# A change to a kernel

A Trainium2 kernel in raw Bass. Each change is traced through the code before it is run; then its result is given, and at the end why.

## The inputs

From the reference program:

~~~python
D_MODEL = 2048
BATCH = 1
SEQ = 256
DEPTH = 1
D_MIX = D_MODEL
SB_HEAD_DIM = 64
SB_WIDTH = D_MIX // 4
SB_HEADS = SB_WIDTH // SB_HEAD_DIM
SSM_WIDTH = D_MIX // 4
SSM_GROUP_CH = 16
SSM_GROUPS = SSM_WIDTH // SSM_GROUP_CH
SSM_STATE = 64
DIFF_WIDTH = D_MIX - SB_WIDTH - SSM_WIDTH
DIFF_HEAD_DIM = 64
DIFF_V_DIM = 2 * DIFF_HEAD_DIM
DIFF_HEADS = DIFF_WIDTH // DIFF_V_DIM
IN_COLS = 3 * SB_WIDTH + SSM_WIDTH + 3 * DIFF_WIDTH
N_GROUPS = 4
EXPERTS_PER_GROUP = 8
N_EXPERTS = N_GROUPS * EXPERTS_PER_GROUP
TOP_K_IN_GROUP = 2
D_EXPERT = D_MODEL // 4
Q_BLOCK = 128
EPS = 1e-6
kernel_name = 'hybrid_sb_s5_diffattn_hmoe'
~~~

The reference program's inputs, by name, type and shape:

~~~text
x: float32 [1, 256, 2048]
norm_mix_g: float32 [1, 2048]
w_in: float32 [1, 2048, 5120]
sb_norm_g: float32 [1, 512]
ssm_lam_re: float32 [1, 32, 64]
ssm_lam_im: float32 [1, 32, 64]
ssm_b_re: float32 [1, 32, 64, 16]
ssm_b_im: float32 [1, 32, 64, 16]
ssm_c_re: float32 [1, 32, 16, 64]
ssm_c_im: float32 [1, 32, 16, 64]
ssm_d: float32 [1, 32, 16]
ssm_log_dt: float32 [1, 32]
ssm_w_glu: float32 [1, 512, 512]
ssm_b_glu: float32 [1, 512]
ssm_norm_g: float32 [1, 512]
diff_lq1: float32 [1, 64]
diff_lk1: float32 [1, 64]
diff_lq2: float32 [1, 64]
diff_lk2: float32 [1, 64]
diff_subln_g: float32 [1, 128]
w_out: float32 [1, 2048, 2048]
norm_ffn_g: float32 [1, 2048]
router_group_w: float32 [1, 2048, 4]
router_group_b: float32 [1, 4]
router_expert_w: float32 [1, 4, 2048, 8]
router_expert_b: float32 [1, 4, 8]
expert_w1: float32 [1, 32, 2048, 512]
expert_w3: float32 [1, 32, 2048, 512]
expert_w2: float32 [1, 32, 512, 2048]
final_norm_g: float32 [2048]
~~~

## The kernel

This version passes the check below. Parts that the changes do not touch are left out, as marked.

~~~python
import concourse.bass as bass
from concourse import mybir
from contextlib import ExitStack
import math
D = 2048
T = 256
P = 128
TB = T // P
DC = D // P
SBW = D // 4
SBH = SBW // 64
SSW = D // 4
SG, SN, SC = SSW // 16, 64, 16
ST = SG * SN // P
# ... lines 15 to 24 left out
UW = 4096
SLOTS_A = 2
SLOTS_B = 6
# ... lines 28 to 32 left out
BLOCKS = ([("u", 0, 3 * SBW)] + [("sbq", 0, 0), ("sbk", 0, SBW), ("sbv", 0, 2 * SBW)]
          + [(k, i, 3 * SBW + SSW + o * (D - SBW - SSW) + 512 * i)
             for i in range(2) for o, k in enumerate(("dfq", "dfk", "dfv"))])
NB = len(BLOCKS)
OUT_UNITS = [[(8 * half + c, o) for c in range(8)] for o, half in ((0, 0), (1, 0))]
OUT_UNITS += [[(8 + c, o) for c in range(4) for o in (0, 1)], [(c, 2) for c in range(8)],
              [(12 + c, o) for c in range(4) for o in (0, 1)]]
OUT_UNITS += [[(8 * half + c, o) for c in range(8)] for o, half in ((2, 1), (3, 0), (3, 1))]
UNITS_A = 2 * NB + len(OUT_UNITS)
ROWS = 8 * UNITS_A
BUFS = 4
def rows_done(part):
# ... lines 45 to 56 stand in the diff
          rg_w, rg_b, re_w, re_b, e_w1, e_w3, e_w2, final_g, out):
    F = mybir.dt.float32
    BF = mybir.dt.bfloat16
    I32 = mybir.dt.int32
    ALU = mybir.AluOpType
    ACT = mybir.ActivationFunctionType
    AX = mybir.AxisListType.X
    ds = bass.ds
    ctx = ExitStack()
    with ctx:
        def sb(name, shape, dt=F):
            return ctx.enter_context(nc.sbuf_tensor(name, shape, dt))
        def sem(name):
            return ctx.enter_context(nc.semaphore(name))
        ring4_at = -(-nc.sbuf_base // 32) * 32
        ring4 = sb("ring4", [P, 4 * UW])
        reg_e = sb("reg_e", [P, 2 * UW])
        reg_x = sb("reg_x", [P, TB * D])
        reg_t_at = -(-nc.sbuf_base // 32) * 32
        reg_t = sb("reg_t", [P, DC * T])
        reg_y_at = -(-nc.sbuf_base // 32) * 32
# ... lines 78 to 83 stand in the diff
        reg_s = sb("reg_s", [P, 4096])
        reg_d_at = -(-nc.sbuf_base // 32) * 32
        reg_d = sb("reg_d", [P, 8192])
        selT = nc.alloc_sbuf_tensor_at("selT", [P, T], R, offset=reg_y_at + 4 * 3584)
        y_hi_t = nc.alloc_sbuf_tensor_at("y_hi_t", [P, D], R, offset=reg_d_at + 4 * 4096)
        y_lo_t = nc.alloc_sbuf_tensor_at("y_lo_t", [P, D], R, offset=reg_d_at + 4 * 6144)
        def slot(s):
            return ring4[:, s * UW:(s + 1) * UW] if s < 4 else reg_e[:, (s - 4) * UW:(s - 3) * UW]
# ... lines 92 to 95 left out
        def unit(s):
            return slot(s).rearrange("p (c n) -> p c n", n=512)
# ... lines 98 to 151 left out
        prow = sb("prow", [DC, 4, P])
        pcol = sb("pcol", [P, 64])
        g_mix, g_ffn = pcol[:, 0:16], pcol[:, 16:32]
        g_sb, g_ssm, b_gl, d_sk = (pcol[:, 32 + 4 * i:36 + 4 * i] for i in range(4))
        g_df = pcol[:, 48:49]
        spar = reg_s[0:ST, 1024:1024 + 3 * P].rearrange("p (k n) -> p k n", n=P)
        sw = sb("sw", [P, 24, ST])
        scol = sw[:, 19:24, :]
        pw = sb("pw", [P, 4, ST])
        dt2 = sb("dt2", [ST, 2])
        ki = sb("ki", [P, ST], I32)
        crT = sb("crT", [P, 2, ST, 32])
# ... lines 164 to 167 left out
        rw = sb("rw", [P, DC, 4 + NE])
        rbias = sb("rbias", [P, 4 + NE])
        g_rows = sb("g_rows", [P, DC])
        g_slot = lamv[:, 3, 0:QE]
        psb = [ctx.enter_context(nc.psum_tensor(f"ps{i}", [P, 512], F)) for i in range(8)]
        pj, at = psb[0:4], psb[4:8]
        def out_bank(o, b):
            return (pj[b], pj[2 + b], at[2 + b], pj[b])[o]
        ring_in = [sem(f"ring_in{i}") for i in range(SLOTS_B)]
        row_hi = sem("row_hi")
        row_lo = sem("row_lo")
        row_used = sem("row_used")
# ... lines 180 to 193 left out
        cst = sem("cst")
        b_zero = sem("b_zero")
        gchain = sem("gchain")
        vchain = sem("vchain")
        achain = sem("achain")
        xsum = sem("xsum")
        xnorm_v = sem("xnorm_v")
# ... lines 201 to 206 stand in the diff
        pT_evac = sem("pT_evac")
        sp_done = sem("sp_done")
        sp_read = sem("sp_read")
        sT_done = sem("sT_done")
        bT_done = sem("bT_done")
        bT_evac = sem("bT_evac")
        cT_done = sem("cT_done")
# ... lines 214 to 324 left out
        def x_piece(u):
            return xt[:, u % 2, :].rearrange("p (q c) -> p c q", c=DC)[:, 8 * (u // 2):8 * (u // 2) + 8, :]
# ... lines 327 to 337 left out
        def _(sp):
            for b in range(TB):
                sp.dma_start(xt[:, b, :], x_v[:, b, :]).then_inc(x_in[b], 16)
            sp.dma_start(spar[:, 0, :], lam_re.rearrange("l (j h) n -> (l j) (h n)", h=2)).then_inc(lam_in, 16)
            sp.dma_start(spar[:, 1, :], lam_im.rearrange("l (j h) n -> (l j) (h n)", h=2)).then_inc(lam_in, 16)
            sp.dma_start(dt2[:, :], log_dt.rearrange("l (j h) -> (l j) h", h=2)).then_inc(lam_in, 16)
            sp.dma_start(prow[:, 0, :], norm_mix_g.rearrange("l (c p) -> (l c) p", p=P)).then_inc(par_in, 16)
            sp.dma_start(prow[:, 1, :], norm_ffn_g.rearrange("l (c p) -> (l c) p", p=P)).then_inc(par_in, 16)
            for i, r in enumerate((sb_norm_g, ssm_norm_g, b_glu)):
                sp.dma_start(prow[4 * i:4 * i + 4, 2, :], r.rearrange("l (c p) -> (l c) p", p=P)).then_inc(par_in, 16)
            sp.dma_start(prow[12:16, 2, :], ssm_d.rearrange("l (q g) c -> (l q) (g c)", q=4)).then_inc(par_in, 16)
            sp.dma_start(prow[0:1, 3, :], subln_g).then_inc(par_in, 16)
            def later_parameters():
                for k, (cn, c) in enumerate(((cnat, c_re), (cnat2, c_im))):
                    cv = c.rearrange("l (q g) c n -> (l g c) q n", q=4)
                    for d in range(2):
                        sp.dma_start(cn[:, :, d, :], cv).then_inc(c_in, 16)
                for i, r in enumerate((lq1, lk1, lq2, lk2)):
                    sp.dma_start(lamv[:, i, :], r.broadcast_to([P, 64])).then_inc(lq_in, 16)
                for k in range(NG):
                    sp.dma_start(rw[:, :, NG + EPG * k:NG + EPG * (k + 1)],
                                 re_w[:, k].rearrange("l (c p) e -> p (l c) e", p=P)).then_inc(rw_in, 16)
                sp.dma_start(rw[:, :, 0:NG], rg_w.rearrange("l (c p) e -> p (l c) e", p=P)).then_inc(rw_in, 16)
                sp.dma_start(g_rows[:, :], norm_ffn_g.rearrange("l (p c) -> p (l c)", p=P)).then_inc(gr_in, 16)
                sp.dma_start(rbias[:, 0:NG], rg_b.broadcast_to([P, NG])).then_inc(rw_in, 16)
                sp.dma_start(rbias[:, NG:], re_b.rearrange("l g e -> l (g e)").broadcast_to([P, NE])).then_inc(rw_in, 16)
            for n in range(UNITS_A):
                s = n % SLOTS_A
                if n < 2 * NB:
                    c0 = BLOCKS[n // 2][2]
                    src = w_in_u[:, 8 * (n % 2):8 * (n % 2) + 8, c0:c0 + 512]
                else:
# ... lines 370 to 376 stand in the diff
                if n == 12:
                    sp.wait_ge(bu_done, ST)
                    for b in range(TB):
                        sp.dma_start(xt[:, b, :], x_v[:, b, :]).then_inc(x2_in, 16)
            def item(n_, e):
                for k in range(6):
                    s = slot_of(k)
                    sp.wait_ge(slot_free, n_ * 6 + k + 1)
                    w = (w1_v, w3_v, w2_v)[k // 2]
                    src = w[:, ds(e, 1), k % 2, :, :]
                    sp.dma_start(unit(s) if k < 4 else unit2(s), src.rearrange("p e c n -> p (e c) n")).then_inc(ring_in[s], 16)
            with sp.Fori(0, NE) as e:
                item(e, e)
            sp.wait_ge(rk_ready, 2)
            extra = sp.value_load(n_extra[0:1, 0:1], min_val=0, max_val=EXTRA - 1)
            with sp.If(extra > 0):
                with sp.Fori(0, extra) as x_:
                    item(x_ + NE, sp.value_load(ids[0:1, ds(x_, 1)], min_val=0, max_val=NE - 1))
            for k in range(2 * TB):
                sp.wait_ge(f_out, k + 1)
                w = slice(D // 2 * (k % 2), D // 2 * (k % 2) + D // 2)
                sp.dma_start(out_v[:, k // 2, w], xt[:, k // 2, w]).then_inc(f_st, 16)
            sp.wait_ge(f_st, 16 * 2 * TB)
        @block.gpsimd
        def _(g):
# ... lines 402 to 406 left out
            G = nc.gpsimd
            link(G.memset(ident[:], 0.0))
            pick_ident = G.affine_select(out=ident[:, :], in_=ident[:, :], compare_op=ALU.not_equal, fill=1.0, base=0,
                                         pattern=[[-1, P]], channel_multiplier=1)
            pick_ident.then_inc(cst, 1)
            for t, val in ((ones, 1.0), (tri_neg, -1.0), (ones_neg, -1.0), (ident_b, 0.0), (ones_b, 1.0),
                           (before_b, 1.0), (mask_b, 0.0), (smask_b, 0.0), (stack2, 0.0), (rowm, 1.0), (cmask, 1.0)):
                last = G.memset(t[:], val)
            link(last)
            def pick(t, pattern, base, cm, op, fill):
                return G.affine_select(out=t, in_=t, compare_op=op, fill=fill, base=base, pattern=pattern,
# ... lines 418 to 429 left out
            link(G.iota(iota_i, [[1, SLOT]], base=0, channel_multiplier=0))
            G.tensor_copy(iota_s[:, :], iota_i).then_inc(cst, 1)
            G.memset(bnat[:, :, :, :], 0.0).then_inc(b_zero, 1)
            g.wait_ge(b_zero, 1)
            for k, b in enumerate((b_re, b_im)):
                bv = b.rearrange("l (j h) n c -> (l h) n j c", h=2)
                for h in range(2):
# ... lines 437 to 462 stand in the diff
                G.tensor_tensor(piece(hr1, u), piece(hn, u), piece(hi, u), ALU.subtract).then_inc(h_r1, 1)
            def h_low(u):
                g.wait_ge(h_mid, u + 1)
                G.tensor_tensor(piece(lo, u), piece(hr1, u), piece(mid, u), ALU.subtract).then_inc(h_lo, 1)
            for u in range(2):
                h_rest(u)
# ... lines 469 to 471 left out
        def _(a):
            A = nc.scalar
            cp = ACT.Copy
            half = D // 2
            a.wait_ge(x_in[0], 16)
            A.activation(xn[:, 0, :], xt[:, 0, :], ACT.Square, accum_out=rmsc[:, 0:1]).then_inc(xsum, 1)
            a.wait_ge(x_in[1], 16)
            A.activation(xn[:, 1, 0:half], xt[:, 1, 0:half], ACT.Square, accum_out=rmsc[:, 14:15]).then_inc(xsum, 1)
            a.wait_ge(rstd_s, 1)
            A.activation(rmsc[:, 4:6], rmsc[:, 2:4], ACT.Sqrt).then_inc(achain, 1)
            a.wait_ge(rstd_s, 2)
# ... lines 483 to 508 stand in the diff
                a.wait_ge(row_used, 16 * (n_ + 1))
                for k in range(2):
                    src = pj[2 * (n_ % 2) + k]
                    if kind == "u":
                        last = A.activation(uT[:, 2 * k:2 * k + 2, :], v3(src[:, :], T), cp)
                    elif kind in ("sbq", "dfq"):
                        q = sq if kind == "sbq" else dq
                        last = A.activation(q[:, 4 * i + 2 * k:4 * i + 2 * k + 2, :], v3(src[:, :], T), cp, scale=QSCALE)
                    elif kind == "sbk":
                        for h in range(2):
                            rows = slice(64 * h, 64 * h + 64)
                            last = A.activation(sk[rows, 4 * k + h:4 * k + h + 3:2, :], v3(src[rows, :], T), cp)
                    elif kind == "dfk":
                        for h in range(2):
                            rows = slice(64 * h, 64 * h + 64)
                            last = A.activation(dk[rows, 4 * i + 2 * k:4 * i + 2 * k + 2, h, :], v3(src[rows, :], T), cp)
                    elif kind == "sbv":
                        last = A.activation(sv[:, k, :], src[:, :], cp)
                    else:
                        last = A.activation(dv[:, k, 512 * i:512 * i + 512], src[:, :], cp)
                last.then_inc(pj_evac, 1)
            evac(0)
            for n_ in range(8):
                k, q = n_ // 4, n_ % 4
                highs(rows_done(P_BT + n_))
                a.wait_ge(bT_done, n_ + 1)
                a.wait_ge(xnorm, 2)
                a.wait_ge(xnorm_v, 2)
                for i in range(4):
# ... lines 538 to 545 stand in the diff
            for q in range(4):
                a.wait_ge(sy_evac, q + 1)
                A.activation(uT[:, q, :], uT[:, q, :], ACT.Gelu_apprx_tanh).then_inc(gelu_s, 1)
            evac(4)
            highs(rows_done(P_GLU))
            for q in range(4):
                a.wait_ge(glu_done, 2 * (q // 2) + 2)
# ... lines 553 to 556 left out
            highs(rows_done(P_SB))
            a.wait_ge(nsum, 1)
            A.activation(rstd_t, at[2][:, 0:T], ACT.Sqrt, scale=1.0 / SSW, bias=lam_s[:, 6:7]).then_inc(nrt, 1)
            for hp in range(SBH // 2):
                p = P_SB + 3 * hp
                highs(rows_done(p))
                a.wait_ge(z_done, hp + 1)
                for k in range(2):
                    A.activation(sp_a[:, k, :], at[k][:, 0:384], ACT.Abs).then_inc(z_abs, 1)
                a.wait_ge(z_abs, 6 * hp + 2)
                if hp == 0:
                    a.wait_ge(nrt, 1)
                A.activation(sp_e[:, :, :], sp_a[:, :, :], ACT.Exp, scale=-1.0).then_inc(z_abs, 2)
                a.wait_ge(z_abs, 6 * hp + 4)
                A.activation(sp_a[:, :, :], sp_e[:, :, :], ACT.Ln, bias=1.0).then_inc(z_abs, 2)
                highs(rows_done(p + 2))
                a.wait_ge(z_cum, hp + 1)
                if hp:
                    a.wait_ge(sbo_done, hp)
                for k in range(2):
                    last = A.activation(sb_w[:, k, :], at[k][:, 0:384], ACT.Exp)
                last.then_inc(z_w, 1)
# ... lines 579 to 585 stand in the diff
            a.wait_ge(ny, 1)
            a.wait_ge(sbo_evac, SBH // 2)
            A.activation(nrm_sq[:, :, :], yT[:, 0:4, :], ACT.Square).then_inc(nsq, 1)
            highs(rows_done(P_SBN))
            a.wait_ge(nsum, 2)
            A.activation(rstd_t, at[3][:, 0:T], ACT.Sqrt, scale=1.0 / SBW, bias=lam_s[:, 6:7]).then_inc(nrt, 1)
            a.wait_ge(lam_sum, 1)
# ... lines 593 to 605 left out
            def df_copy(h):
                a.wait_ge(d_pv, h + 1)
                A.activation(yT[:, 8 + h, :], at[3][:, (h % 2) * T:(h % 2) * T + T], cp).then_inc(d_y, 1)
# ... lines 609 to 611 left out
            def df_roots(k):
                a.wait_ge(nsum, 3 + k)
                a.wait_ge(ny, 2 + k)
                for i in range(2):
                    last = A.activation(df_rt[:, 512 * i:512 * i + 512], at[i][:, :], ACT.Sqrt, scale=1.0 / P, bias=lam_s[:, 6:7])
                last.then_inc(nrt, 1)
            def y_high(k):
                if k == 0:
                    a.wait_ge(row_used, 16 * NB)
                a.wait_ge(ny, (2, 1, 3, 4)[k])
                A.activation(act_hi[:, 4 * k:4 * k + 4, :], yT[:, 4 * k:4 * k + 4, :], cp).then_inc(y_hi, 1)
            for h in range(4):
                highs(rows_done(P_DF + 3 * h))
# ... lines 625 to 631 stand in the diff
            highs(rows_done(P_DFN))
            df_roots(0)
            y_high(0)
            evac(9)
            y_high(1)
            for h in range(4, DFH):
                highs(rows_out(0) + 4 * (h - 4))
                df_exp(h)
                highs(rows_out(0) + 4 * (h - 3))
                df_copy(h)
                if h == 6:
                    y_high(2)
            df_squares(1)
            highs(rows_out(2) + 2)
            df_roots(1)
            highs(rows_out(3) + 2)
            y_high(3)
            def h_squares(k):
                a.wait_ge(h_add, TB * (k + 1))
                w = slice(512 * k, 512 * k + 512)
                for b in range(TB):
                    last = A.activation(hr1[:, b, w], xt[:, b, w], ACT.Square, accum_out=fin[:, 4 * b + k:4 * b + k + 1])
                last.then_inc(h_sq, 1)
            def h_evac(n_):
                a.wait_ge(tr_done, DC // 2 + n_ + 1)
                for k in range(2):
                    c = 2 * n_ + k
                    last = A.activation(h_T[:, c, :], pj[2 + n_ % 2][:, k * T:(k + 1) * T], cp, scale=g_ffn[:, c:c + 1])
                last.then_inc(tr_evac, 1)
            highs(rows_out(5))
            h_squares(0)
            h_squares(1)
            highs(rows_out(6))
# ... lines 665 to 667 left out
            highs(rows_out(6) + 4)
            h_evac(2)
            h_evac(3)
            highs(rows_out(7))
            h_evac(4)
            h_evac(5)
            highs(rows_out(8))
# ... lines 675 to 679 left out
            def h_high(u):
                if u < 2:
                    A.activation(piece(hn, u), x_piece(u), cp, scale=rmsc[:, 10 + u % 2:11 + u % 2]).then_inc(hn_s, 1)
                A.activation(piece(hi, u), x_piece(u), cp, scale=rmsc[:, 10 + u % 2:11 + u % 2]).then_inc(h_hi, 1)
            def h_middle(u):
                a.wait_ge(h_r1 if u < 2 else h_r1_v, u % 2 + 1)
                A.activation(piece(mid, u), piece(hr1, u), cp).then_inc(h_mid, 1)
# ... lines 687 to 698 left out
            def a_up(n_):
                a.wait_ge(slot_free, used(n_, 2))
                a.wait_ge(e_hT, n_ + 1)
                A.activation(a1, psb[0][:, :], cp).then_inc(e_a1, 1)
            def a_down(i_, n_, q):
                a.wait_ge(slot_free, used(n_, 6))
                a.wait_ge(e_comb, i_ * 8 + 1)
                for k in range(4):
                    A.activation(y_hi_t[64 * q:64 * q + 64, 512 * k:512 * k + 512],
                                 psb[3 + k // 2][64 * (k % 2):64 * (k % 2) + 64, :], cp).then_inc(e_yhi, 1)
# ... lines 709 to 721 left out
            for b in range(TB):
# ... lines 723 to 730 left out
        def _(v):
# ... lines 732 to 738 left out
            def exp_rows(dst, src, k, f, t, kint):
# ... lines 740 to 742 left out
                link(V.tensor_scalar(k, t, MAGIC, -126.0, ALU.subtract, ALU.max))
# ... lines 744 to 761 left out
            v.wait_ge(rstd_s, 2)
            for i in range(2):
                w = slice(half * i, half * i + half)
                V.tensor_scalar(xn[:, 1, w], xt[:, 1, w], rmsc[:, 7:8], None, ALU.mult).then_inc(xnorm_v, 1)
            v.wait_ge(lam_in, 16 * 3)
            V.tensor_copy(spar[:, 2, :].rearrange("p (h n) -> p h n", h=2),
                          dt2[:, :].unsqueeze(2).broadcast_to([ST, 2, 64])).then_inc(sp_done, 1)
# ... lines 769 to 780 stand in the diff
            v.wait_ge(sp_read, 1)
            R = lambda i: sw[:, i, :]
            exp_rows(R(16), R(2), R(5), R(6), R(7), ki[:, :])
            link(V.tensor_tensor(R(2), R(0), R(16), ALU.mult))
            link(V.tensor_tensor(R(3), R(1), R(16), ALU.mult))
            exp_rows(R(4), R(2), R(5), R(6), R(7), ki[:, :])
            link(V.tensor_scalar(R(5), R(3), 1.0 / (2 * math.pi), MAGIC, ALU.mult, ALU.add))
            link(V.tensor_scalar(R(5), R(5), MAGIC, None, ALU.subtract))
# ... lines 789 to 813 left out
            link(V.tensor_scalar(R(10), R(10), 1.0, None, ALU.subtract))
# ... lines 815 to 820 left out
            link(V.tensor_tensor(R(16), R(16), R(17), ALU.subtract))
# ... lines 822 to 824 left out
            fre = scol[:, 3, :].unsqueeze(2).broadcast_to([P, ST, 32])
            fim = scol[:, 4, :].unsqueeze(2).broadcast_to([P, ST, 32])
# ... lines 827 to 830 left out
            for o, (f0, f1, op, sg) in enumerate(((fre, fim, ALU.subtract, 1.0), (fim, fre, ALU.add, -1.0))):
# ... lines 832 to 842 left out
            while w_ < T:
                pr = pw[:, 0, :].unsqueeze(2).broadcast_to([P, ST, w_])
                pi = pw[:, 1, :].unsqueeze(2).broadcast_to([P, ST, w_])
                er, ei = ph[:, 0, :, 0:w_], ph[:, 1, :, 0:w_]
                t1 = reg_d[:, 0:2048].rearrange("p (j t) -> p j t", j=ST)[:, :, 0:w_]
                t2 = reg_d[:, 2048:4096].rearrange("p (j t) -> p j t", j=ST)[:, :, 0:w_]
                V.tensor_tensor(t1, er, pr, ALU.mult)
                link(V.tensor_tensor(t2, ei, pi, ALU.mult))
                link(V.tensor_tensor(ph[:, 0, :, w_:2 * w_], t1, t2, ALU.subtract))
# ... lines 852 to 855 left out
                if w_ < T:
# ... lines 857 to 859 left out
                    link(V.tensor_tensor(pw[:, 0, :], pw[:, 2, :], pw[:, 3, :], ALU.subtract))
            def ph_b(k, j):
                return ph[:, k, j, :].unsqueeze(1).broadcast_to([P, 2, T])
            def s_tile(j):
# ... lines 864 to 868 left out
                V.tensor_tensor(vv[:, 0, :], ab[:, 0, 0, :], ab[:, 1, 1, :], ALU.subtract)
# ... lines 870 to 882 left out
                V.tensor_tensor(st[:, 1, :], df[:, 0, 1, :], df[:, 1, 0, :], ALU.subtract).then_inc(s_state, 1)
# ... lines 884 to 887 left out
            for j in range(ST):
# ... lines 889 to 909 left out
            for hp in range(SBH // 2):
                v.wait_ge(z_abs, 6 * hp + 6)
                if hp:
                    v.wait_ge(z_cum, hp)
# ... lines 914 to 918 left out
            link(V.tensor_tensor(lam_s[:, 4:5], lam_s[:, 2:3], lam_s[:, 3:4], ALU.subtract))
# ... lines 920 to 934 left out
            def df_diff(h):
# ... lines 936 to 943 left out
                V.scalar_tensor_tensor(df_a[:, 0:P], df_p0[:, 0:P], ri[:, 0:1], df_t[:, 0:P], ALU.mult, ALU.subtract)
                V.scalar_tensor_tensor(df_a[:, P:3 * P], df_p1[:, 0:T], ri[:, 2:3], df_t[:, P:3 * P],
                                       ALU.mult, ALU.subtract).then_inc(d_a, 1)
# ... lines 947 to 955 left out
            def y_low(k):
                v.wait_ge(y_hi, k + 1)
                w = slice(4 * k, 4 * k + 4)
                V.tensor_tensor(act_lo[:, w, :], yT[:, w, :], act_hi[:, w, :], ALU.subtract).then_inc(y_lo, 1)
# ... lines 960 to 973 left out
            v.wait_ge(x2_in, 16 * TB)
            for k in range(4):
                v.wait_ge(row_used, rows_out((5, 5, 6, 8)[k]))
                for b in range(TB):
                    w = slice(512 * k, 512 * k + 512)
                    V.tensor_tensor(xt[:, b, w], out_bank(k, b)[:, :], xt[:, b, w], ALU.add).then_inc(h_add, 1)
            v.wait_ge(tr_done, DC)
            for k in range(2):
                c = DC - 2 + k
                last = V.tensor_scalar(h_T[:, c, :], pj[3][:, k * T:(k + 1) * T], g_ffn[:, c:c + 1], None, ALU.mult)
            last.then_inc(tr_evac, 1)
# ... lines 985 to 993 left out
            for b in range(TB):
# ... lines 995 to 997 left out
            def along(ap, w):
                return ap.broadcast_to([P, TB, w])
            def first_hit(dst, src, mx, w):
                link(V.reduce_max(mx, src, axis=AX))
                link(V.tensor_tensor(r_tp[:, :, 0:w], src, along(mx, w), ALU.is_ge))
                link(V.tensor_tensor(r_tp[:, :, 0:w], r_tp[:, :, 0:w], r_desc[:, 0:w].unsqueeze(1).broadcast_to([P, TB, w]), ALU.mult))
                link(V.reduce_max(r_mx, r_tp[:, :, 0:w], axis=AX))
                link(V.tensor_tensor(dst, r_tp[:, :, 0:w], along(r_mx, w), ALU.is_equal))
            o4 = [P, TB, NG, EPG]
# ... lines 1007 to 1010 left out
            V.tensor_tensor(r_xg[:, :, 0:NG], lg[:, :, 0:NG], along(r_gm, NG), ALU.subtract)
# ... lines 1012 to 1016 left out
            V.tensor_tensor(r_xg[:, :, NG:NG + 1], r_m2, r_m1, ALU.subtract).then_inc(rt_m, 1)
# ... lines 1018 to 1025 left out
            V.tensor_scalar(pos, pos, 1.0, None, ALU.subtract).then_inc(rk_ready, 1)
            v.wait_ge(rk_ready, 1)
            def extra_items():
# ... lines 1029 to 1032 left out
                link(V.tensor_tensor(x_c, x_e, x_n, ALU.subtract))
                V.tensor_copy(n_extra, x_e[:, NE - 1:NE])
                o8, o9 = [P, EXTRA, NE], [P, TB, EXTRA, NE]
# ... lines 1036 to 1043 left out
                link(V.tensor_scalar(x_c, x_c, 1.0, float(SLOT), ALU.subtract, ALU.mult))
                link(V.tensor_tensor(x_q[:, :, :], pos, x_c.unsqueeze(1).broadcast_to([P, TB, NE]), ALU.add))
# ... lines 1046 to 1048 left out
                V.scalar_tensor_tensor(posx[:, :, NE:], iota_s[:, 0:EXTRA].unsqueeze(1).broadcast_to([P, TB, EXTRA]), -float(SLOT),
# ... lines 1050 to 1056 left out
            gfb = g_rows[:, :].unsqueeze(2).broadcast_to([P, DC, P])
            def select_slots(i_, n0, nq):
                ob3 = [P, nq, SLOT]
                for b in range(TB):
# ... lines 1061 to 1063 left out
            def select_weights(i_, n0, nq):
                ob3 = [P, nq, SLOT]
                v.wait_ge(e_sel, i_ + 1)
                for b in range(TB):
# ... lines 1068 to 1071 left out
            def h_low(u):
                v.wait_ge(h_mid, u + 1)
                V.tensor_tensor(piece(lo, u), piece(hr1, u), piece(mid, u), ALU.subtract).then_inc(h_lo_v, 1)
            def h_rest(u):
                v.wait_ge(h_hi, u + 1)
                V.scalar_tensor_tensor(piece(hr1, u), x_piece(u), rmsc[:, 10 + u % 2:11 + u % 2], piece(hi, u),
                                       ALU.mult, ALU.subtract).then_inc(h_r1_v, 1)
# ... lines 1079 to 1109 left out
            def v_down(n_, q):
                for k in range(4):
                    v.wait_ge(e_yhi, n_ * 4 + k + 1)
                    w = slice(512 * k, 512 * k + 512)
                    last = V.tensor_tensor(y_lo_t[64 * q:64 * q + 64, w], psb[3 + k // 2][64 * (k % 2):64 * (k % 2) + 64, :],
                                           y_hi_t[64 * q:64 * q + 64, w], ALU.subtract)
# ... lines 1116 to 1161 left out
            for b in range(TB):
# ... lines 1163 to 1171 left out
        @block.tensor
        def _(pe):
            M = nc.tensor.matmul
            TR = nc.tensor.transpose
            pe.wait_ge(cst, 1)
            for m in range(DC // 2):
                if m % 4 == 0:
# ... lines 1179 to 1185 stand in the diff
                        last = TR(pj[m % 4][:, k2 * T + b * P:k2 * T + b * P + P], xn[:, b, c * P:(c + 1) * P], ident[:, :])
                last.then_inc(tr_done, 1)
                if m == 1:
                    pe.wait_ge(par_in, 16 * 7)
                    for i in range(3):
                        TR(at[0][:, 16 * i:16 * i + 16], prow[:, i, :], ident[0:16, 0:16])
                    TR(at[0][:, 48:49], prow[0:1, 3, :], ident[0:1, 0:1]).then_inc(pT_done, 1)
# ... lines 1193 to 1203 left out
                k, q = n_ // 4, n_ % 4
                TR(at[2 + n_ % 2][:, 0:P], bnat[:, k, 4 * q:4 * q + 4, :].rearrange("p a c -> p (a c)"), ident[:, :]).then_inc(bT_done, 1)
            def c_transpose(k):
                if k == 0:
                    pe.wait_ge(c_in, 16 * 4)
                    pe.wait_ge(pT_evac, 1)
                    pe.wait_ge(sp_read, 1)
# ... lines 1211 to 1217 stand in the diff
                return last
# ... lines 1219 to 1226 stand in the diff
                if part % 8 == 0:
# ... lines 1228 to 1239 stand in the diff
                            last = products(banks[b][:, :], [t[:, b * P:(b + 1) * P] for t in x_], w, cc == 0, cc == DC - 1)
                    else:
                        for ct in range(4):
                            last = products(banks[ct // 2][:, (ct % 2) * T:(ct % 2) * T + T], [t[:, ct * P:(ct + 1) * P] for t in w], x_,
                                            cc == 0 and ct % 2 == 0, cc == DC - 1)
                    last.then_inc(row_used, 1)
            def s_in(j):
# ... lines 1247 to 1252 left out
                for k in range(2):
                    last = M(at[j % 2][:, k * T:(k + 1) * T], bpad[:, k, j, :], uT[:, j // 4, :], start=True, stop=True)
                last.then_inc(bu_done, 1)
            def s_y(j):
# ... lines 1257 to 1261 left out
                M(o, crT[:, 0, j, :], s_s[j % 2][:, 0, :], start=True, stop=False)
                last = M(o, crT[:, 1, j, :], s_s[j % 2][:, 1, :], start=False, stop=True)
                last.then_inc(sy_used, 1)
            def glu():
                pe.wait_ge(glu_in, 16)
                pe.wait_ge(gelu_s, 4)
                for co in range(4):
                    for c in range(4):
                        last = M(at[co // 2][:, (co % 2) * T:(co % 2) * T + T], glu_w[:, c, co * P:(co + 1) * P], uT[:, c, :],
                                 start=c == 0, stop=c == 3)
                    last.then_inc(glu_done, 1)
            def sums4(n_, bank):
                pe.wait_ge(nsq, n_)
                for q in range(4):
                    last = M(bank[:, 0:T], ones[:, :], nrm_sq[:, q, :], start=q == 0, stop=q == 3)
                last.then_inc(nsum, 1)
            def sb_scores(hp):
                if hp == 0:
                    pe.wait_ge(pj_evac, 4)
                    pe.wait_ge(glu_sig, 4)
                else:
                    pe.wait_ge(z_w, hp)
                for k in range(2):
                    h = 2 * hp + k
                    z = at[k]
                    M(z[:, 0:T], sk[:, h, 0:P], sq[:, hp, :], start=True, stop=True, skip_group_check=True)
                    M(z[:, T:T + P], sk[:, h, P:T], sq[:, hp, P:T], start=False, stop=True, skip_group_check=True)
                    M(z[:, 0:P], ident_b[:, :], smask_b[:, :], start=False, stop=True, skip_group_check=True)
                    last = M(z[:, T:T + P], ident_b[:, :], smask_b[:, :], start=False, stop=True, skip_group_check=True)
                last.then_inc(z_done, 1)
            def sb_cum(hp):
                pe.wait_ge(z_sp, hp + 1)
                for k in range(2):
                    z = at[k]
                    M(z[:, 0:T], tri_neg[:, :], sp_t[:, k, 0:T], start=False, stop=True, skip_group_check=True)
                    M(z[:, P:T], ones_neg[:, :], sp_t[:, k, T:T + P], start=False, stop=True, skip_group_check=True)
                    last = M(z[:, T:T + P], tri_neg[:, :], sp_t[:, k, T:T + P], start=False, stop=True, skip_group_check=True)
                last.then_inc(z_cum, 1)
            def sb_out(hp):
                pe.wait_ge(z_w, hp + 1)
                if hp:
                    pe.wait_ge(sbo_evac, hp)
                else:
                    pe.wait_ge(nrt, 1)
                for k in range(2):
                    h = 2 * hp + k
                    o = at[2][64 * k:64 * k + 64, :]
                    M(o[:, 0:T], sv[:, 0, 64 * h:64 * h + 64], sb_w[:, k, 0:T], start=True, stop=True)
                    last = M(o[:, P:T], sv[:, 1, 64 * h:64 * h + 64], sb_w[:, k, T:T + P], start=False, stop=True, skip_group_check=True)
                last.then_inc(sbo_done, 1)
            def df_scores(h):
# ... lines 1313 to 1315 left out
                if h == 4:
                    pe.wait_ge(pj_evac, NB - 1)
# ... lines 1318 to 1320 left out
                M(at[0][:, 0:2 * P], dq[:, h, 0:P], dk[:, h, :, 0:P], start=True, stop=False)
                M(at[0][:, 0:2 * P], ident_b[:, :], mask_b[:, :, :], start=False, stop=True)
                M(at[1][:, :], dq[:, h, P:T], dk[:, h, :, :], start=True, stop=True)
                M(at[1][:, :].rearrange("p (r k) -> p r k", r=2)[:, :, P:T], ident_b[:, :], mask_b[:, :, :],
                  start=False, stop=True, skip_group_check=True).then_inc(d_sc, 1)
# ... lines 1326 to 1332 left out
            def df_out(h):
                pe.wait_ge(d_aT, h + 1)
                if h == 4:
                    pe.wait_ge(pj_evac, NB)
# ... lines 1337 to 1339 left out
                M(o, dv[:, 0, h * P:(h + 1) * P], df_aT[:, 0:T], start=True, stop=True)
                M(o[:, P:T], dv[:, 1, h * P:(h + 1) * P], df_aT[:, T:T + P], start=False, stop=True,
                  skip_group_check=True).then_inc(d_pv, 1)
            def df_sums(k):
                pe.wait_ge(nsq, 3 + k)
                pe.wait_ge(d_exp, 4 * k + 4)
                for i in range(2):
                    last = M(at[i][:, :], ones[:, :], df_sq[:, 512 * i:512 * i + 512], start=True, stop=True)
                last.then_inc(nsum, 1)
            steps = [[] for _i in range(8 * NB)]
# ... lines 1350 to 1353 left out
            for k in range(ST + 2):
                if k < ST:
                    steps[S_STEP[k]].append((s_in, k))
                if k >= 2:
                    steps[S_STEP[k]].append((s_y, k - 2))
            steps[P_GLU].append((glu,))
            steps[P_SB].append((sums4, 1, at[2]))
            for hp in range(SBH // 2):
                p = P_SB + 3 * hp
                steps[p].append((sb_scores, hp))
                steps[p + 2].append((sb_cum, hp))
                steps[p + 3].append((sb_out, hp))
            steps[P_SBN].append((sums4, 2, at[3]))
            for h in range(4):
                p = P_DF + 3 * h
# ... lines 1369 to 1372 left out
            for part in range(8 * NB):
# ... lines 1374 to 1376 left out
            def out_rows(n_, which=range(8)):
                for i in which:
                    cc, o = OUT_UNITS[n_][i]
                    if cc == 0:
                        pe.wait_ge(*((pj_evac, NB - 1), (pj_evac, NB), (d_y, DFH), (h_add, 2))[o])
                    w = next_row()
                    pe.wait_ge(y_lo, cc // 4 + 1)
                    if n_ >= len(OUT_UNITS) - SLOTS_A and i == 7:
                        pe.sem_inc(slot_free, 1)
                    for b in range(TB):
                        last = products(out_bank(o, b)[:, :], [t[:, cc, b * P:(b + 1) * P] for t in (act_hi, act_lo)], w,
                                        cc == 0, cc == DC - 1)
                    last.then_inc(row_used, 1)
# ... lines 1390 to 1397 left out
            df_sums(1)
            out_rows(2, range(2, 8))
            out_rows(3)
            pe.wait_ge(ny, 4)
            pe.sem_inc(slot_free, 2)
            def h_transpose(k):
# ... lines 1404 to 1417 stand in the diff
                    for b in range(TB):
                        last = M(at[0][:, 36 * b:36 * b + 36], h_T[:, c, b * P:(b + 1) * P], rw[:, c, :],
                                 start=c == 0 and b == 0, stop=c == DC - 1, skip_group_check=True)
                if k == 3:
                    last.then_inc(rt_done, 1)
            out_rows(4)
# ... lines 1424 to 1432 left out
            pe.wait_ge(row_used, ROWS)
# ... lines 1434 to 1438 left out
            M(at[1][:, 0:NE], before_b[:, :], selb[:, 0, :], start=True, stop=True)
            M(at[1][:, NE:2 * NE], before_b[:, :], selb[:, 1, :], start=True, stop=False)
            M(at[1][:, NE:2 * NE], ones_b[:, :], selb[:, 0, :], start=False, stop=True)
            M(at[2][:, 0:NE], ones_b[:, :], selb[:, 0, :], start=True, stop=False)
            M(at[2][:, 0:NE], ones_b[:, :], selb[:, 1, :], start=False, stop=True).then_inc(rk_done, 1)
            pe.sem_inc(e_hT, 1)
            pe.sem_inc(e_comb, 1)
            def landed(n_, k):
                s = slot_of(k)
                base = 16 * (UNITS_A // SLOTS_A) if s < SLOTS_A else 0
                pe.wait_ge(ring_in[s], n_ * 16 + base + 16)
                return s
            def gather(i_, ns, first=False):
                pe.wait_ge(e_sel, i_ + 1)
                for c in range(DC):
# ... lines 1454 to 1460 left out
                    for part in (hi, mid, lo):
                        for b in range(TB):
                            last = M(psb[bank][:, (c % 4) * P:(c % 4) * P + ns], part[:, b, c * P:(c + 1) * P],
# ... lines 1464 to 1467 left out
            def gates(i_, nq):
                pe.wait_ge(e_selw, i_ + 1)
                for q in range(nq):
                    for b in range(TB):
                        for k in range(2):
                            last = M(psb[7][64 * k:64 * k + 64, q:q + 1], selW[:, b, q, :], ones[:, 0:1],
                                     start=b == 0 and q == 0, stop=b == 1, skip_group_check=True)
                last.then_inc(e_gs, 1)
            def up(n_, q, m, halves):
                for half in halves:
                    s = landed(n_, 2 * m + half)
                    for c in range(8):
                        cc = 8 * half + c
                        i = c % 2
                        last = M(psb[m][64 * i:64 * i + 64, :], xeT[:, cc, 64 * q:64 * q + 64], unit(s)[:, c, :],
                                 start=cc < 2, stop=cc >= DC - 2)
                    last.then_inc(slot_free, 1)
            def turn(n_):
                for m, (ready, src) in enumerate(((e_a1, a1), (e_a3, a3))):
                    pe.wait_ge(ready, n_ + 1)
                    for f in range(EC):
                        last = M(psb[2][:, 256 * m + 64 * f:256 * m + 64 * f + 64], src[:, f * P:(f + 1) * P], stack2[:, :],
                                 start=True, stop=True)
                last.then_inc(e_hT, 1)
            def down(n_):
                pe.wait_ge(e_h, n_ + 2)
                for half in range(2):
                    s = landed(n_, 4 + half)
                    for f in range(2):
                        for i in range(4):
                            last = M(psb[3 + i // 2][64 * (i % 2):64 * (i % 2) + 64, :], hT[:, 2 * half + f, :],
# ... lines 1499 to 1501 left out
            def combine(i_, ks):
                for k in ks:
# ... lines 1504 to 1507 left out
                    M(psb[6 + k % 2][:, :], selT[:, b * P:b * P + P], y_hi_t[:, w], start=True, stop=False)
                    M(psb[6 + k % 2][:, :], selT[:, b * P:b * P + P], y_lo_t[:, w], start=False, stop=True).then_inc(e_comb, 1)
            def slots_to_rows(i_):
                pe.wait_ge(e_gev, i_ * 4 + 4)
                for b in range(TB):
                    last = M(psb[5][:, b * P:b * P + P], selS[:, b, :, :].rearrange("p q s -> p (q s)"), ident_b[:, :],
# ... lines 1514 to 1583 left out
~~~

## The check

Each version is built for the chip and then run in the instruction-level simulator with its race detector on. The run must end, and the outputs must be finite and agree with the reference within bounds. A version can fail by a data race, a semaphore race, a deadlock, NaN or inf, wrong values, a read of memory that it has not written, or a refusal by the build. The simulator fills memory that was never written with NaN and refuses most reads of bytes that still belong to an earlier tile.

## Change 1, to the kernel above

~~~diff
--- before.py
+++ after.py
@@ -45,12 +45,14 @@
     return 2 * (part + 1)
 def rows_out(n):
     return 8 * (2 * NB + n)
+NAT = 5
+R0 = 16 * NAT
 P_BT = 8
-S_STEP = [20 + 3 * k // 2 for k in range(ST + 2)]
-P_GLU = S_STEP[-1] + 3
+S_STEP = [16 + 5 * k // 4 for k in range(ST + 2)]
+P_GLU = S_STEP[-1] + 4
 P_SB = P_GLU + 2
 P_SBN = P_SB + 3 * (SBH // 2) + 1
-P_DF = P_SBN + 1
+P_DF = P_SBN + 2
 P_DFN = P_DF + 14
 def build(nc, x, norm_mix_g, w_in, sb_norm_g, lam_re, lam_im, b_re, b_im, c_re, c_im, ssm_d, log_dt,
           w_glu, b_glu, ssm_norm_g, lq1, lk1, lq2, lk2, subln_g, w_out, norm_ffn_g,
@@ -78,6 +80,7 @@
         reg_y = sb("reg_y", [P, DC * T])
         R = mybir.dt.float32r
         act_hi = nc.alloc_sbuf_tensor_at("act_hi", [P, DC, T], R, offset=reg_t_at)
+        act_x = ring4[:, 2 * UW:3 * UW].rearrange("p (c t) -> p c t", t=T)
         act_lo = nc.alloc_sbuf_tensor_at("act_lo", [P, DC, T], R, offset=ring4_at + 4 * 2 * UW)
         w_hi = nc.alloc_sbuf_tensor_at("w_hi", [P, BUFS, 512], R, offset=ring4_at + 4 * 3 * UW)
         w_lo = nc.alloc_sbuf_tensor_at("w_lo", [P, BUFS, 512], R, offset=ring4_at + 4 * (3 * UW + BUFS * 512))
@@ -201,6 +204,8 @@
         tr_evac_v = sem("tr_evac_v")
         xnorm = sem("xnorm")
         rstd_s = sem("rstd_s")
+        x_hi = sem("x_hi")
+        x_lo = sem("x_lo")
         tr_done = sem("tr_done")
         tr_evac = sem("tr_evac")
         pT_done = sem("pT_done")
@@ -370,7 +375,10 @@
                     (c0, o), (c1, o1) = OUT_UNITS[n - 2 * NB][0], OUT_UNITS[n - 2 * NB][-1]
                     src = w_out_u[:, c0:c1 + 1, 512 * o:512 * o1 + 512]
                 if n >= SLOTS_A:
-                    sp.wait_ge(row_lo, 8 * (n - SLOTS_A + 1))
+                    if 8 * (n - SLOTS_A + 1) <= R0:
+                        sp.wait_ge(row_used, 8 * (n - SLOTS_A + 1))
+                    else:
+                        sp.wait_ge(row_lo, 8 * (n - SLOTS_A + 1) - R0)
                 sp.dma_start(slot(s).rearrange("p (c n) -> p c n", n=src.shape[-1]), src).then_inc(ring_in[s], 16)
                 if n == 1:
                     later_parameters()
@@ -437,26 +445,32 @@
                     g.dma_start(bnat[64 * h:64 * h + 64, k, :, 16 * h:16 * h + 16], bv[h]).then_inc(b_in, 16)
             G.memset(ph[:, 0, :, 0:1], 1.0)
             G.memset(ph[:, 1, :, 0:1], 0.0).then_inc(k_zero, 1)
-            row = [0]
+            row = [R0]
             def lows(done):
                 while row[0] < min(done + BUFS, ROWS):
                     i = row[0]
                     u, c = i // 8, i % 8
-                    g.wait_ge(row_hi, i + 1)
+                    g.wait_ge(row_hi, i - R0 + 1)
                     G.tensor_tensor(w_lo[:, i % BUFS, :], unit(u % SLOTS_A)[:, c, :], w_hi[:, i % BUFS, :], ALU.subtract).then_inc(row_lo, 1)
                     row[0] += 1
-                g.wait_ge(row_lo, row[0])
-            lows(rows_done(7))
+                g.wait_ge(row_lo, row[0] - R0)
+            def x_low(chunks):
+                for c in chunks:
+                    g.wait_ge(row_used, R0 - DC + c + 1)
+                    G.tensor_tensor(act_lo[:, c, :], act_x[:, c, :], act_hi[:, c, :], ALU.subtract).then_inc(x_lo, 1)
             g.wait_ge(k_zero, 1)
             g.wait_ge(cT_done, 2)
             link(G.memset(sk[64:128, 0:8:2, :], 0.0))
             G.memset(sk[0:64, 1:8:2, :], 0.0).then_inc(dk_zero, 1)
             g.wait_ge(dk_zero, 1)
-            lows(rows_done(S_STEP[-1]))
             g.wait_ge(sy_used, ST)
             link(G.memset(dk[64:128, :, 0, :], 0.0))
             G.memset(dk[0:64, :, 1, :], 0.0).then_inc(dk_zero, 1)
             g.wait_ge(dk_zero, 2)
+            g.wait_ge(x_hi, 1)
+            x_low(range(0, 12))
+            lows(R0)
+            x_low(range(12, DC))
             lows(ROWS)
             def h_rest(u):
                 g.wait_ge(h_hi, u + 1)
@@ -483,26 +497,24 @@
             for i in range(2):
                 w = slice(half * i, half * i + half)
                 A.activation(xn[:, 0, w], xt[:, 0, w], cp, scale=rmsc[:, 6:7]).then_inc(xnorm, 1)
-            row = [0]
+            row = [R0]
             def highs(done):
                 while row[0] < min(done + BUFS, ROWS):
                     i = row[0]
                     u, c = i // 8, i % 8
                     if c == 0:
                         a.wait_ge(ring_in[u % SLOTS_A], 16 * (u // SLOTS_A + 1))
-                    if i >= BUFS:
+                    if i - R0 >= BUFS:
                         a.wait_ge(row_used, i - BUFS + 1)
                     A.activation(w_hi[:, i % BUFS, :], unit(u % SLOTS_A)[:, c, :], cp).then_inc(row_hi, 1)
                     row[0] += 1
             a.wait_ge(pT_evac, 1)
-            for n_ in range(DC // 2):
+            for n_ in range(0, DC // 2, 2):
                 a.wait_ge(tr_done, n_ + 1)
                 for k in range(2):
                     c = 2 * n_ + k
-                    last = A.activation(act_hi[:, c, :], pj[n_ % 4][:, k * T:(k + 1) * T], cp, scale=g_mix[:, c:c + 1])
+                    last = A.activation(act_x[:, c, :], pj[n_ % 4][:, k * T:(k + 1) * T], cp, scale=g_mix[:, c:c + 1])
                 last.then_inc(tr_evac, 1)
-                if n_ >= 4:
-                    highs(n_ - 3 - BUFS)
             def evac(n_):
                 kind, i, _c = BLOCKS[n_]
                 highs(16 * (n_ + 1))
@@ -538,8 +550,14 @@
                     last = A.activation(bpad[:, k, 4 * q + i, :], at[2 + n_ % 2][:, 0:P], cp, scale=rowm[:, i:i + 1])
                 last.then_inc(bT_evac, 1)
             a.wait_ge(dk_zero, 1)
-            for n_ in (1, 2, 3):
-                evac(n_)
+            evac(1)
+            a.wait_ge(tr_evac_v, DC // 4)
+            a.wait_ge(tr_evac, DC // 4)
+            for k in range(4):
+                last = A.activation(act_hi[:, 4 * k:4 * k + 4, :], act_x[:, 4 * k:4 * k + 4, :], cp)
+            last.then_inc(x_hi, 1)
+            evac(2)
+            evac(3)
             highs(rows_done(S_STEP[-1]))
             a.wait_ge(s_state, ST)
             a.dma_start(glu_w[:, :, :], w_glu.rearrange("l (c p) n -> p (l c) n", p=P)).then_inc(glu_in, 16)
@@ -579,7 +597,7 @@
                 highs(rows_done(p + 3))
                 a.wait_ge(sbo_done, hp + 1)
                 A.activation(yT[:, hp, :], at[2][:, 0:T], cp).then_inc(sbo_evac, 1)
-                if hp == 0:
+                if hp == 1:
                     a.wait_ge(dk_zero, 2)
                     evac(5)
             evac(6)
@@ -625,7 +643,7 @@
                 df_exp(h)
                 highs(rows_done(P_DF + 3 * h + 3))
                 df_copy(h)
-                if h == 1:
+                if h == 2:
                     evac(7)
             df_squares(0)
             evac(8)
@@ -769,12 +787,11 @@
             v.wait_ge(pT_done, 1)
             V.tensor_copy(pcol[:, 0:49], at[0][:, 0:49]).then_inc(pT_evac, 1)
             v.wait_ge(pT_evac, 1)
-            for n_ in range(DC // 2):
-                v.wait_ge(tr_evac, n_ + 1)
+            for n_ in range(1, DC // 2, 2):
+                v.wait_ge(tr_done, n_ + 1)
                 for k in range(2):
                     c = 2 * n_ + k
-                    last = V.scalar_tensor_tensor(act_lo[:, c, :], pj[n_ % 4][:, k * T:(k + 1) * T], g_mix[:, c:c + 1],
-                                                  act_hi[:, c, :], ALU.mult, ALU.subtract)
+                    last = V.tensor_scalar(act_x[:, c, :], pj[n_ % 4][:, k * T:(k + 1) * T], g_mix[:, c:c + 1], None, ALU.mult)
                 last.then_inc(tr_evac_v, 1)
             v.wait_ge(sT_done, 1)
             V.tensor_copy(sw[:, 0:3, :], at[1][:, 0:3 * ST].rearrange("p (k j) -> p k j", j=ST)).then_inc(sp_read, 1)
@@ -1179,7 +1196,7 @@
                     pe.wait_ge(xnorm, m // 4 + 1)
                     pe.wait_ge(xnorm_v, m // 4 + 1)
                 if m >= 4:
-                    pe.wait_ge(tr_evac_v, m - 3)
+                    pe.wait_ge(tr_evac if m % 2 == 0 else tr_evac_v, (m - 4) // 2 + 1)
                 for k2 in range(2):
                     for b in range(TB):
                         c = 2 * m + k2
@@ -1211,7 +1228,7 @@
                 for q in range(4):
                     last = TR(at[k][:, P * q:P * q + P], (cnat, cnat2)[k][:, q, :, :].rearrange("p d n -> p (d n)"), ident[:, :])
                 last.then_inc(cT_done, 1)
-            row = [0]
+            row = [R0]
             def products(out, lhs, rhs, first, last_):
                 for i, (p, q) in enumerate(((0, 0), (0, 1), (1, 0))):
                     last = M(out, lhs[p], rhs[q], start=first and i == 0, stop=last_ and i == 2, skip_group_check=True)
@@ -1219,8 +1236,24 @@
             def next_row():
                 i = row[0]
                 row[0] += 1
-                pe.wait_ge(row_lo, i + 1)
+                pe.wait_ge(row_lo, i - R0 + 1)
                 return w_hi[:, i % BUFS, :], w_lo[:, i % BUFS, :]
+            def native_row(n_, cc, banks):
+                u = 2 * n_ + cc // 8
+                if cc % 8 == 0:
+                    pe.wait_ge(ring_in[u % SLOTS_A], 16 * (u // SLOTS_A + 1))
+                if n_ == 0:
+                    pe.wait_ge(tr_evac if cc // 2 % 2 == 0 else tr_evac_v, cc // 4 + 1)
+                w = unit(u % SLOTS_A)[:, cc % 8, :]
+                if BLOCKS[n_][0] == "sbv":
+                    for b in range(TB):
+                        last = M(banks[b][:, :], act_x[:, cc, b * P:(b + 1) * P], w, start=cc == 0, stop=cc == DC - 1,
+                                 skip_group_check=True)
+                else:
+                    for ct in range(4):
+                        last = M(banks[ct // 2][:, (ct % 2) * T:(ct % 2) * T + T], w[:, ct * P:(ct + 1) * P], act_x[:, cc, :],
+                                 start=cc == 0 and ct % 2 == 0, stop=cc == DC - 1, skip_group_check=True)
+                return last
             def project(part):
                 n_ = part // 8
                 kind = BLOCKS[n_][0]
@@ -1228,12 +1261,16 @@
                     if n_ >= 2:
                         pe.wait_ge(pj_evac, n_ - 1)
                     elif n_ == 0:
-                        pe.wait_ge(tr_evac_v, DC // 2 - 2)
+                        pe.wait_ge(tr_evac, 3)
+                        pe.wait_ge(tr_evac_v, 3)
                 banks = pj[2 * (n_ % 2):2 * (n_ % 2) + 2]
                 for cc in (2 * (part % 8), 2 * (part % 8) + 1):
+                    if n_ < NAT:
+                        native_row(n_, cc, banks).then_inc(row_used, 1)
+                        continue
                     w = next_row()
-                    if n_ == 0:
-                        pe.wait_ge(tr_evac_v, cc // 2 + 1)
+                    if n_ == NAT:
+                        pe.wait_ge(x_lo, cc + 1)
                     x_ = act_hi[:, cc, :], act_lo[:, cc, :]
                     if kind in ("sbv", "dfv"):
                         for b in range(TB):
@@ -1404,14 +1441,14 @@
                 pe.wait_ge(h_add, TB * (k + 1))
                 for m in (2 * k, 2 * k + 1):
                     if m >= 2:
-                        pe.wait_ge(tr_evac, DC // 2 + m - 1)
+                        pe.wait_ge(tr_evac, DC // 4 + m - 1)
                     for k2 in range(2):
                         for b in range(TB):
                             c = 2 * m + k2
                             last = TR(pj[2 + m % 2][:, k2 * T + b * P:k2 * T + b * P + P], xt[:, b, c * P:(c + 1) * P], ident[:, :])
                     last.then_inc(tr_done, 1)
             def h_logits(k):
-                pe.wait_ge(tr_evac, DC // 2 + 2 * k + 2)
+                pe.wait_ge(tr_evac, DC // 4 + 2 * k + 2)
                 if k == 0:
                     pe.wait_ge(rw_in, 16 * 7)
                 for c in range(4 * k, 4 * k + 4):
~~~

### Trace

1. Hunks in order.
 - Constants: NAT=5, R0=80. `S_STEP` becomes 16+5k//4, and `P_GLU`, `P_SB`, `P_SBN`, `P_DF` and `P_DFN` move.
 - `act_x` is an fp32 view of ring4 slot 2, the bytes of `act_lo`.
 - Semaphores `x_hi` and `x_lo` are new.
 - SP: refills wait on `row_used` up to R0, then on `row_lo` less R0.
 - Pool: `lows` starts at row 80, `x_low` writes `act_lo`, and two `lows` calls are gone.
 - ACT: `highs` starts at 80, even transposes go to `act_x`, and `act_hi` is copied after `evac(1)`. evac(5) moves to hp 1 and evac(7) to h 2.
 - V: odd transposes go to `act_x`.
 - PE: split evac waits, `native_row`, an `x_lo` wait, and h waits based on DC//4.

2. Numbers. ST=16 and NB=10, with 8 parts per block and two rows per part. `S_STEP` runs 16, 17, 18, 19, 21, ... and S_STEP[17]=16+21=37. So P_GLU=41, P_SB=43, P_SBN=56, P_DF=58 and P_DFN=72, all below 80. Blocks 0 to 4 (u, sbq, sbk, sbv, dfq) are native and cover rows 0 to 79. The only token-major one is `sbv`, which `native_row` tests for.

3. Is the transpose ping-pong still closed? PE writes `pj[m % 4]`. ACT increments `tr_evac` for n_=0,2,4,6 and V increments `tr_evac_v` for 1,3,5,7. PE waits: m=4 on tr_evac 1 (n_=0), m=5 on tr_evac_v 1 (n_=1), m=6 on tr_evac 2 (n_=2), m=7 on tr_evac_v 2 (n_=3). Each wait names the previous reader of that bank. Block 0 uses pj[0] and pj[1], last holding m=4 and m=5, and waits 3 on both semaphores. Block 1 uses pj[2] and pj[3], holding m=6 and m=7. The chunk waits at cc=12 and cc=14 require 4 on each before block 1. No bank conflict follows.

4. Is each `act_x` chunk written before it is read? Chunk cc comes from n_=cc//2, the (cc//4+1)th evacuation of its parity. `pe.wait_ge(tr_evac if cc // 2 % 2 == 0 else tr_evac_v, cc // 4 + 1)` says exactly that: cc=0 gives tr_evac 1, cc=6 gives tr_evac_v 2, cc=15 gives tr_evac_v 4. V reads `g_mix` after `v.wait_ge(pT_evac, 1)`, and ACT waits on it too. V no longer waits on ACT, but its subtract operand is gone as well. Its input is guarded by `tr_done`.

5. PSUM accumulation in native rows. At cc=0, ct=0 starts bank 0 columns 0 to 255. ct=1 has start false, and by the Trainium skill page on PSUM a matmul without `first_mm` overwrites where the bit is clear; ct=0 cleared the whole bank. ct=2 and ct=3 do the same in the second bank. cc=1 to 15 add. For sbv each b owns its own full bank. Operands are fp32 SBUF on both sides and the output is 512 fp32 at most, which is legal.

6. SP refill. n=2 waits row_used 8, so unit 0's rows are complete. n=11 waits 80, so unit 9 is finished. n=12 gives 88>80, hence row_lo 8, that is rows 80 to 87 of unit 10. Row_lo also implies row_hi, so both readers are finished. Unit 10 was loaded at row_used 72, after unit 8. PE's ring wait for u=9 is ring_in[1] 16*5 and ACT's for u=10 is ring_in[0] 16*6; each slot has one DMA outstanding at a time.

7. Does the in-place `act_lo` write destroy data still wanted? `x_low(c)` waits row_used 64+c+1. Row 64+c is the last native row to use chunk c. ACT's read of all of `act_x` completes at `x_hi`, which increments on the last copy of a FIFO queue and which Pool waits on first. Those copies wait tr_evac 4 and tr_evac_v 4. The Pool op reads and writes the same chunk elementwise at the same addresses and width. PE block 5 waits `x_lo` cc+1, and through it `x_hi`. Clean.

8. Deadlock around row 80. Pool order is sk zeros (cT_done 2), dk zeros (sy_used 16, step 37), x_hi, x_low 0..11 (row_used 65..76), lows 80..83, x_low 12..15 (row_used 77..80). Lows 80..83 need ACT highs, issued inside `evac(4)`: `highs(80)` yields 80..83 with no row_used wait, since i-R0<4. ACT gets there after the gelus, which need sy_evac following step 37. PE parts 38 and 39 need neither. PE part 40 waits pj_evac 4, met by evac(0..3), then row_lo 1 and x_lo 1, both reachable. Earlier `highs` calls reach at most rows_done(37)+4=80 and issue nothing.

9. The early ACT and PE cycle. Block 2 at part 16 needs pj_evac 1, and evac(0) precedes the bT loop. bT runs in parts 8..15. evac(1) needs row_used 32 and `dk_zero` 1. Block 3 at part 24 needs evac(1), and block 4 at part 32 needs evac(2), which needs row_used 48, part 23. These chain forward. The waits inside `s_in` and `s_y` are left out. The old S_STEP[2] of 23 came before the pj_evac 2 wait at part 24, so the old schedule gave the steps up to S_STEP[2] no evac(1) ordering through that wait.

10. evac(5) at hp=1. In that pass `highs(rows_done(48))` reaches row 101, needing row_used 98, part 48. Block 6 there needs pj_evac 5, already given by evac(4). Then sbo_done 2 comes from step 49. Block 7 at part 56 needs pj_evac 6, and the loop passes hp=1 before that. evac(6) needs row_used 112, the end of part 55, while block 8 at 64 wants pj_evac 7. No cycle.

11. evac(7) at h=2. `highs(rows_done(67))` needs row_used 136; block 8 at 64 has pj_evac 7. Block 9 at 72 wants 8, and evac(7) precedes h=3, whose highs stop at row_used 142, part 70. evac(8) needs 144, part 71. Then `df_roots(0)` needs nsum 3 from step 72. Progress continues.

12. Buffers w_hi and w_lo. Row 84 waits row_used 81, so row 80's matmuls are done. Pool's w_lo write waits row_hi i-79, issued after that wait. PE waits row_lo i-79. Consistent.

13. Removed `lows` calls as hidden fences. The first implied row_used 16 before the sk memset. `cT_done` 2 is still waited and PE completes matmuls in order, so all earlier transposes are covered. The dk memset still waits sy_used 16. What sk and dk overlay is left out, and no printed reader loses its ordering.

14. Late counts. tr_evac starts the h phase at 4 instead of 8. `h_transpose` waits 4+m-1 and `h_logits` 4+2k+2, at most 12, matching 4+8. V's final increment waits tr_done 16, which follows m=7's wait for 10, so thresholds cannot be met by the wrong one. Left-out lines might use old totals; none printed does.

15. Weighing: no fault is found. The riskiest access is Pool writing `act_lo` over `act_x`, closed by `g.wait_ge(row_used, R0 - DC + c + 1)` after `g.wait_ge(x_hi, 1)`. What remains is unprinted waits and overlays under the earlier schedule. The forecast is a pass.

Verdict before the run: it passes the check (chance of passing: 82 in 100).

### Result

The version deadlocked.

~~~text
DeadlockException: Deadlock detected!
simulate(): machine quiescent with 53 timeline(s) still parked — deadlock:
  core 0 I-1055: parked on SemWait { wait: SyncWait { sync_type: semaphore, id: 108, ant_name: Some("row_used"), wait_mode: sem_ge_imm, wait_value: Some(160), wait_reg: None }, receive_overhead_ns: 4 }
  core 0 I-129: parked on SemWait { wait: SyncWait { sync_type: semaphore, id: 107, ant_name: Some("row_lo"), wait_mode: sem_ge_imm, wait_value: Some(72), wait_reg: None }, receive_overhead_ns: 0 }
  core 0 I-2163: parked on SemWait { wait: SyncWait { sync_type: semaphore, id: 109, ant_name: Some("y_hi"), wait_mode: sem_ge_imm, wait_value: Some(1), wait_reg: None }, receive_overhead_ns: 7 }
  core 0 I-4292: parked on SemWait { wait: SyncWait { sync_type: semaphore, id: 107, ant_name: Some("row_lo"), wait_mode: sem_ge_imm, wait_value: Some(71), wait_reg: None }, receive_overhead_ns: 29 }
[cut]
~~~

## Trying a fix

The message, cut after four waits, shows ACT at `row_used` 160 in `y_high(0)`, V in `y_low(0)` at `y_hi` 1, PE at `row_lo` 71 in `next_row` (row 150), and SP at `row_lo` 72 for unit 20 (8*19-80). The last printed `highs` before `y_high(0)` is `highs(rows_done(P_DFN))`. With P_DFN=72 it stops at 146+4=150, so rows 0 to 149 are supplied. Row 150 would come from `evac(9)`, behind the wait. Before the change P_DFN was 78, and 158+4=162 covered 160. The earlier `S_STEP` and the constants built on it set the fault off. ACT must supply rows up to 159 before waiting; `highs(16 * NB)` beside that wait does so for any P_DFN and keeps `y_high(0)` before `evac(9)`. No other printed ACT wait on a row count lacks its `highs`.

~~~diff
--- before.py
+++ after.py
@@ -636,4 +636,5 @@
             def y_high(k):
                 if k == 0:
+                    highs(16 * NB)
                     a.wait_ge(row_used, 16 * NB)
                 a.wait_ge(ny, (2, 1, 3, 4)[k])
~~~

`highs(160)` issues rows 150 to 163. Row 163 waits `row_used` 160, which needs only rows up to 159, and unit 20 needs `row_lo` 72, row 151. None of these needs `y_hi`, so the cycle opens. The later `highs` in `evac(9)` then issues nothing, and the order of buffer writes stays. The remaining risk is a fault the deadlock hid: a left-out `tr_evac` total, an overlay of `act_hi` or `act_x`, or values. Chance of passing: 85 in 100.

The patched version passed the check.

The run confirms that the deadlock is gone and that no hidden fault shows in the simulator; the patched version was not run on a chip. The patch cures the fault and gives up nothing: `y_high(0)` needed `row_used` 160 already. Calling `evac(9)` before `y_high(0)` would likely serve too. One correction: rows 0 to 149 were not all supplied by `highs`; with `row = [R0]` it issued rows 80 to 149, and the rest are native.

## Why change 1 failed

The deciding rule comes from the code: a wait may not precede, on its own in-order queue, the work that feeds it. Before the change the slack was two rows: `highs(rows_done(P_DFN))` reached row 161, past the last projection row, 159. The Trainium skill's page on PSUM states that the ScalarE queue is strict FIFO, so a chip would hang too (not run).

The trace in hindsight. Step 11 went wrong. It followed ACT as far as "`df_roots(0)` needs nsum 3 from step 72. Progress continues." and stopped one call short of `y_high(0)`. It did not check the `row_used` wait inside `y_high` against the rows that ACT had issued before it. Step 2 had already computed the P_DFN that decides it.

Step 15 put the riskiest place in the `act_lo` overlay, which the message does not involve and which the patched version leaves as it was. It also named unprinted waits and overlays as all that remained, while the wait that hangs and the `highs` calls before it are printed.

To carry over. When step constants such as P_DFN move earlier, recompute for every wait on `row_used` how many rows the same queue has issued before it (`rows_done(part)` + BUFS), including waits inside helpers that the diff leaves alone.
